# Loading the fourth weight block of each MLP quad once, with its raw copy and its sum alternating between two buffers

A Trainium2 kernel in raw Bass, reviewed for correctness before it was run.

## The reference

~~~python
import math
import jax, jax.numpy as jnp
from jax import lax
import numpy as np
D_MODEL = 2048
BATCH = 1
SEQ = 512
DEPTH = 1
DEC_BATCH = 8
DEC_SEQ = 4
PAST_LEN = 4096
PAGE_SIZE = 128
N_MEM = 256
POOL_WIDTH = D_MODEL // 2
CONV_WIDTH = D_MODEL - POOL_WIDTH
POOL_WINDOWS = (2, 4, 8, 16)
N_POOL_GROUPS = len(POOL_WINDOWS)
POOL_GC = POOL_WIDTH // N_POOL_GROUPS
POOL_BUF = max(POOL_WINDOWS) - 1
CONV_K = 3
CONV_BUF = CONV_K - 1
N_CONV_HEADS = 8
IN_COLS = POOL_WIDTH + 3 * CONV_WIDTH
N_XHEADS = 4
XHEAD_DIM = D_MODEL // N_XHEADS
D_FF = 4 * D_MODEL
EPS = 1e-6
kernel_name = "hymba_pool_conv_memxattn_step"
def _rms(x, g):
    xf = x.astype(jnp.float32)
    y = xf * lax.rsqrt(jnp.mean(xf * xf, axis=-1, keepdims=True) + EPS)
    return (y * g.astype(jnp.float32)).astype(x.dtype)
def _pool_mixer(u_prev, u, pos0, w_pool, pool_scale):
    Bn, L, _ = u.shape
    ext = jnp.concatenate([u_prev, u], axis=1).astype(jnp.float32)
    cs = jnp.concatenate([jnp.zeros((Bn, 1, POOL_WIDTH), jnp.float32),
                          jnp.cumsum(ext, axis=1)], axis=1)
    end = cs[:, POOL_BUF + 1:POOL_BUF + 1 + L]
    pos = pos0 + jnp.arange(L)
    outs = []
    for g, w in enumerate(POOL_WINDOWS):
        sl = slice(g * POOL_GC, (g + 1) * POOL_GC)
        start = cs[:, POOL_BUF + 1 - w:POOL_BUF + 1 - w + L, sl]
        count = jnp.minimum(w, pos + 1).astype(jnp.float32)[None, :, None]
        mean = (end[..., sl] - start) / count
        d = (mean - u[..., sl].astype(jnp.float32)).astype(u.dtype)
        outs.append(jnp.einsum('blc,cd->bld', d, w_pool[g]))
    y = jnp.concatenate(outs, axis=-1) * pool_scale
    new_prev = jnp.concatenate([u_prev, u], axis=1)[:, -POOL_BUF:]
    return y, new_prev
def _conv_mixer(conv_prev, bg, cg, v, conv_w):
    L = v.shape[1]
    z = cg * v
    ext = jnp.concatenate([conv_prev, z], axis=1)
    c = conv_w[0] * ext[:, 0:L] + conv_w[1] * ext[:, 1:L + 1] + conv_w[2] * ext[:, 2:L + 2]
    return bg * c, ext[:, -CONV_BUF:]
def _mem_kv(mem, g_mem, w_k, w_v):
    m = _rms(mem, g_mem)
    Bn = mem.shape[0]
    k = (m @ w_k).reshape(Bn, N_MEM, N_XHEADS, XHEAD_DIM)
    v = (m @ w_v).reshape(Bn, N_MEM, N_XHEADS, XHEAD_DIM)
    return k, v
def _cross_attn(h, k, v, w_q, w_o):
    Bn, L, _ = h.shape
    q = (h @ w_q).reshape(Bn, L, N_XHEADS, XHEAD_DIM)
    s = jnp.einsum('blhd,bmhd->bhlm', q, k).astype(jnp.float32) / math.sqrt(XHEAD_DIM)
    p = jax.nn.softmax(s, axis=-1).astype(h.dtype)
    o = jnp.einsum('bhlm,bmhd->blhd', p, v).reshape(Bn, L, D_MODEL)
    return o @ w_o
def _layer(x, mem_k, mem_v, pool_prev, conv_prev, pos0,
           norm_mix, w_in, w_pool, pool_scale, conv_w, w_out,
           norm_attn, w_q, w_o, norm_mlp, w_up, w_down):
    h = _rms(x, norm_mix)
    proj = h @ w_in
    u = proj[..., :POOL_WIDTH]
    bg = proj[..., POOL_WIDTH:POOL_WIDTH + CONV_WIDTH]
    cg = proj[..., POOL_WIDTH + CONV_WIDTH:POOL_WIDTH + 2 * CONV_WIDTH]
    v = proj[..., POOL_WIDTH + 2 * CONV_WIDTH:]
    ya, new_pool = _pool_mixer(pool_prev, u, pos0, w_pool, pool_scale)
    yb, new_conv = _conv_mixer(conv_prev, bg, cg, v, conv_w)
    x = x + jnp.concatenate([ya, yb], axis=-1) @ w_out
    x = x + _cross_attn(_rms(x, norm_attn), mem_k, mem_v, w_q, w_o)
    hm = _rms(x, norm_mlp) @ w_up
    x = x + jnp.square(jax.nn.relu(hm)) @ w_down
    return x, new_pool, new_conv
def setup_inputs(seed: int = 0) -> dict:
    key = jax.random.key(seed)
    ks = jax.random.split(key, 24)
    f = jnp.float32
    n = lambda k, shape, s: jax.random.normal(k, shape, f) * s
    return {
        "x_prompt": n(ks[0], (BATCH, SEQ, D_MODEL), 1.0),
        "x_sample": n(ks[1], (DEC_BATCH, DEC_SEQ, D_MODEL), 1.0),
        "mem_prompt": n(ks[2], (BATCH, N_MEM, D_MODEL), 1.0),
        "cache_mem_k": n(ks[3], (DEPTH, DEC_BATCH, N_MEM, N_XHEADS, XHEAD_DIM), 1.0),
        "cache_mem_v": n(ks[4], (DEPTH, DEC_BATCH, N_MEM, N_XHEADS, XHEAD_DIM), 1.0),
        "state_pool": n(ks[5], (DEPTH, DEC_BATCH, POOL_BUF, POOL_WIDTH), 1.0),
        "state_conv": n(ks[6], (DEPTH, DEC_BATCH, CONV_BUF, CONV_WIDTH), 1.0),
        "norm_mix": 1.0 + n(ks[7], (DEPTH, D_MODEL), 0.05),
        "w_in": n(ks[8], (DEPTH, D_MODEL, IN_COLS), D_MODEL ** -0.5),
        "w_pool": n(ks[9], (DEPTH, N_POOL_GROUPS, POOL_GC, POOL_GC), POOL_GC ** -0.5),
        "pool_scale": 1.0 + n(ks[10], (DEPTH, POOL_WIDTH), 0.05),
        "conv_w": n(ks[11], (DEPTH, CONV_K, CONV_WIDTH), CONV_K ** -0.5),
        "w_out": n(ks[12], (DEPTH, D_MODEL, D_MODEL), D_MODEL ** -0.5),
        "norm_attn": 1.0 + n(ks[13], (DEPTH, D_MODEL), 0.05),
        "norm_mem": 1.0 + n(ks[14], (DEPTH, D_MODEL), 0.05),
        "w_q": n(ks[15], (DEPTH, D_MODEL, D_MODEL), D_MODEL ** -0.5),
        "w_k": n(ks[16], (DEPTH, D_MODEL, D_MODEL), D_MODEL ** -0.5),
        "w_v": n(ks[17], (DEPTH, D_MODEL, D_MODEL), D_MODEL ** -0.5),
        "w_o": n(ks[18], (DEPTH, D_MODEL, D_MODEL), D_MODEL ** -0.5),
        "norm_mlp": 1.0 + n(ks[19], (DEPTH, D_MODEL), 0.05),
        "w_up": n(ks[20], (DEPTH, D_MODEL, D_FF), D_MODEL ** -0.5),
        "w_down": n(ks[21], (DEPTH, D_FF, D_MODEL), D_FF ** -0.5),
        "norm_final": 1.0 + n(ks[22], (D_MODEL,), 0.05),
    }
def reference(x_prompt, x_sample, mem_prompt, cache_mem_k, cache_mem_v, state_pool, state_conv,
              norm_mix, w_in, w_pool, pool_scale, conv_w, w_out,
              norm_attn, norm_mem, w_q, w_k, w_v, w_o,
              norm_mlp, w_up, w_down, norm_final):
    xp, xs = x_prompt, x_sample
    pool_p, conv_p, memk_p, memv_p, pool_s, conv_s = [], [], [], [], [], []
    for l in range(DEPTH):
        lw = (norm_mix[l], w_in[l], w_pool[l], pool_scale[l], conv_w[l], w_out[l],
              norm_attn[l], w_q[l], w_o[l], norm_mlp[l], w_up[l], w_down[l])
        mk, mv = _mem_kv(mem_prompt, norm_mem[l], w_k[l], w_v[l])
        zp = jnp.zeros((xp.shape[0], POOL_BUF, POOL_WIDTH), xp.dtype)
        zc = jnp.zeros((xp.shape[0], CONV_BUF, CONV_WIDTH), xp.dtype)
        xp, npool, nconv = _layer(xp, mk, mv, zp, zc, 0, *lw)
        pool_p.append(npool); conv_p.append(nconv); memk_p.append(mk); memv_p.append(mv)
        xs, spool, sconv = _layer(xs, cache_mem_k[l], cache_mem_v[l], state_pool[l], state_conv[l],
                                  PAST_LEN, *lw)
        pool_s.append(spool); conv_s.append(sconv)
    y_prompt = _rms(xp, norm_final)
    y_sample = _rms(xs, norm_final)
    return (y_prompt, y_sample,
            jnp.stack(pool_p), jnp.stack(conv_p), jnp.stack(memk_p), jnp.stack(memv_p),
            jnp.stack(pool_s), jnp.stack(conv_s))
_drawn_inputs = setup_inputs
def setup_inputs(seed=0):
    import zlib
    import numpy as np
    out = dict(_drawn_inputs(seed))
    spreads = {}
    factors = {'norm_attn': 8.0}
    for name, (base, spread) in spreads.items():
        noise = np.random.default_rng([zlib.crc32(name.encode()), seed]).standard_normal(out[name].shape)
        drawn = base * np.exp(spread * noise) if base else spread * noise
        out[name] = __import__('jax').numpy.asarray(drawn.astype(out[name].dtype))
    for name, factor in factors.items():
        out[name] = (out[name] * factor).astype(out[name].dtype)
    return out
~~~

## The kernel before

This version passed the check below.

Parts that the change does not touch are left out, as marked.

~~~python
import concourse.bass as bass
from concourse import mybir
from contextlib import ExitStack, contextmanager
F32 = mybir.dt.float32
F32R = mybir.dt.float32r
ACT = mybir.ActivationFunctionType
ALU = mybir.AluOpType
AX = mybir.AxisListType
ds = bass.ds
P = 128
D = 2048
KT = D // P
SEQ, NB, DEC = 512, 8, 4
SAMPLE = NB * DEC
TOK = SEQ + SAMPLE
HALF = TOK // 2
CH = 8
MEM = 256
HEADS, HT = 4, 4
HD = HT * P
FF_CHUNKS = 8
WINDOWS = (16, 8, 4, 2)
PAD = 16
POOL_LINE = PAD + SEQ + NB * (PAD + DEC)
POOL_KEEP = 15
CPAD = 2
CONV_LINE = CPAD + SEQ + NB * (CPAD + DEC)
EPS = 1e-6
SCALE = float(HD) ** -0.5
RING = 4
UNIT = 1024
MEM_PIECES = ((0, 2), (2, 4), (4, 8), (8, 12), (12, 16))
G_MIX, G_ATTN, G_MEM, G_MLP, G_FINAL = (KT * n for n in range(5))
POOL_SCALE = 5 * KT
CONV_W = POOL_SCALE + CH
ONES = CONV_W + 3 * CH
IDENT = ONES + P
INV = IDENT + P
OWN = INV + PAD
PARAMS = OWN + 2 * SAMPLE
PHASES = [
# ... lines 42 to 60 left out
COUNTS = ("units", "tiles", "rounded", "values", "b", "a", "squares")
def starts():
    at, out = dict.fromkeys(COUNTS, 0), {}
    for name, *adds in PHASES:
        out[name] = dict(at)
        for key, add in zip(COUNTS, adds):
            at[key] += add
    return out, at
START, TOTAL = starts()
UNITS = TOTAL["units"]
GROUPS = 4
SETS = 4
TURNS = 12
MLP = START["up_0"]["units"]
QUADS = 32
PRODUCTS = 7
SLOT_OF = (2, 3, 0, 1, 2, 3, 0)
FREED_BY = (3, 3, 3, 7, 4, 4, 4)
SOURCE_OF = (0, 1, 0, 4, 2, 1, 3)
SUM_OF = {2: 3, 3: 1, 4: 2, 5: 4}
STAGED_AT = (0, 1, 4, 5, 3, 2, 6)
HK = CH // 2
LAST = ((0, 0), (1, 1), (0, 1), (1, 0))
ORDER = [p // 2 + CH * (p % 2) for p in range(KT)]
RELU_AT = (7, 4, 5, 6)
# ... lines 86 to 89 left out
class Steps:
# ... lines 91 to 100 left out
    @contextmanager
    def loop(self, first, last, each):
        before = self.base + self.n
        with self.eng.Fori(first, last) as i:
            self.base, self.n = before + (i - first) * each, 0
            yield i
            assert self.n == each, (self.n, each)
        self.base, self.n = before + (last - first) * each, 0
def build(nc, weights, x_t, mem_t, params, cache_k, cache_v, pool_state, conv_state,
          y_t, k_t, v_out, pool_new, conv_new):
    ctx = ExitStack()
    with ctx:
# ... lines 113 to 120 left out
        A = at("inner_a", [P, KT, 2, TOK], F32R, a_at)
        B = at("inner_b", [P, CH, 2, TOK], F32R, b_at)
        MEMS = at("mem_split", [P, KT, 2, MEM], F32R, b_at)
        Q = at("queries", [P, KT, TOK], F32, b_at)
        a_half = a_at + CH * 2 * TOK * 4
        MEM_RAW = at("mem_raw", [P, KT, MEM], F32, a_half)
        x_at = room(KT * TOK * 4)
        X = at("residual", [P, KT, TOK], F32, x_at)
        RAW = at("unit_raw", [P, RING, UNIT], F32, room(RING * UNIT * 4))
        WHI = at("unit_high", [P, RING, UNIT], F32R, room(RING * UNIT * 4))
        WLO = at("unit_low", [P, RING, UNIT], F32R, room(RING * UNIT * 4))
        PAR = at("par", [P, PARAMS], F32, room(PARAMS * 4))
        RSTD_AT = room(TOK * 4)
        RSTD = at("rstd", [P, TOK], F32, RSTD_AT)
        SUMS = at("square_sums", [P, TOK], F32, room(TOK * 4))
        RSTDM = at("rstd_mem", [P, MEM + 2], F32, room((MEM + 2) * 4))
        t_at = room(5 * POOL_LINE * 4)
        TA, TB, TC, TD, TE = (at(f"temp_{n}", [P, POOL_LINE], F32, t_at + n * POOL_LINE * 4) for n in range(5))
        PSTATE = at("pool_state_in", [P, 2, NB * PAD], F32, room(2 * NB * PAD * 4))
        PNEW = at("pool_new_out", [P, 2, (NB + 1) * POOL_KEEP], F32, room(2 * (NB + 1) * POOL_KEEP * 4))
        CSTATE = at("conv_state_in", [P, CH, NB * CPAD], F32, room(CH * NB * CPAD * 4))
        cnew_at = room(CH * (NB + 1) * CPAD * 4)
        CNEW = at("conv_new_out", [P, CH, (NB + 1) * CPAD], F32, cnew_at)
        ROWMAX, NEGMAX, ROWSUM, ROWINV = (
            at(name, [P, 12], F32, room(48)) for name in ("row_max", "row_negmax", "row_sum", "row_inv"))
        assert place[0] <= nc.sbuf_usable_end, place[0]
        KV = at("kv_heads", [P, 2, UNIT], F32, a_half)
        CACHE_A = at("cache_ring_a", [P, 2, GROUPS, 512], F32, a_half + 8192)
        PTH = at("probs_turned_high", [P, 2, SEQ], F32R, a_half + 24576)
        PS = at("sample_probs_turned", [P, 2, 2, P], F32, a_half + 28672)
        OS = at("sample_out", [P, 2, HD], F32, a_half + 30720)
# ... lines 152 to 160 left out
        SUMW = at("unit_sum", [P, UNIT], F32, misc_at)
        UP_P1, UP_P6 = X[:, 0, 0:HALF], X[:, 1, 0:HALF]
        PARTIAL = at("partial", [P, 2, HALF], F32, x_at + 8 * TOK * 4)
        SCALE2 = X[:, 2:4, 0:HALF]
        XS = [X[:, 0:2, HALF:TOK], X[:, 2:4, HALF:TOK]]
        HM = at("hidden", [P, CH, HALF], F32, x_at + 4 * TOK * 4)
        SUM0 = at("unit_sum_first", [P, UNIT], F32, t_at + 2 * POOL_LINE * 4)
        STAGE = at("hidden_staged", [P, PRODUCTS, 2, HALF], F32R, x_at + 19584)
        STAGE_END = at("hidden_staged_last", [P, PRODUCTS, 2, HALF], F32R, slots_at[PRODUCTS - 1])
        SQ = at("squares_two", [P, 2, 2, TOK], F32, a_at)
        SQSUM = at("squares_sum", [P, 2, TOK], F32, a_at + 8704)
        RSTDF = at("rstd_final", [P, TOK], F32, a_at + 13056)
        FA, FB, FC = (at(f"final_{n}", [P, TOK], F32, a_at + 15232 + n * TOK * 4) for n in range(3))
        SCALE_E = at("scale_eps", [P, 2, HALF], F32, a_at + 30464)
        SQL = at("squares_last", [P, 4, 2, HALF], F32, a_at + 21760)
        x_kept = nc.dram_tensor("residual_kept", (KT, P, TOK), F32, kind="Internal").ap()
        scale_kept = nc.dram_tensor("scale_kept", (P, 2, HALF), F32, kind="Internal").ap()
        hidden7 = nc.dram_tensor("hidden_kept", (FF_CHUNKS, PRODUCTS, P, HK, 2, HALF), F32, kind="Internal").ap()
        CACHE_T = at("cache_ring_t", [P, 2, GROUPS, 512], F32, t_at)
        CACHE_LOW = at("cache_low_a", [P, SETS, GROUPS, 512], F32, a_at)
        CACHE_B = at("cache_low_b", [P, 2, GROUPS, 512], F32, b_at)
        PROBS = at("probs", [P, 12, MEM], F32, t_at)
        KEYS = at("keys_even", [P, UNIT], F32, t_at + 12288)
        PTL = at("probs_turned_low", [P, 2, SEQ], F32R, t_at + 12288)
        assert cnew_at - t_at >= 16384 and CH * 2 * TOK * 4 >= 34816
        M = ctx.enter_context(nc.psum_tensor("psum_main", [P, 4, 512], F32))
        S = ctx.enter_context(nc.psum_tensor("psum_side", [P, 4, 512], F32))
        def sem(name):
            return ctx.enter_context(nc.semaphore(name))
# ... lines 190 to 219 left out
        tok_ready = [sem(f"tok_ready_{i}") for i in range(PRODUCTS)]
        mlp_raw = [sem(f"mlp_raw_{n}") for n in range(5)]
        mlp_sum = sem("mlp_sum")
        mlp_high = sem("mlp_high")
        mlp_ready = sem("mlp_ready")
        mlp_used = sem("mlp_used")
        act_read = sem("act_read")
# ... lines 227 to 244 left out
        pool_kept = sem("pool_kept")
        pool_stored = [sem(f"pool_stored_{n}") for n in range(2)]
        group_done = sem("group_done")
        conv_loaded = sem("conv_loaded")
        conv_kept = sem("conv_kept")
        conv_stored = sem("conv_stored")
        keys_loaded = [sem(f"keys_loaded_{n}") for n in range(2)]
        values_loaded = [sem(f"values_loaded_{n}") for n in range(2)]
        cache_loaded = [sem(f"cache_loaded_{n}") for n in range(2)]
        cache_v_loaded = [sem(f"cache_v_loaded_{n}") for n in range(2 * SETS)]
        cache_used = sem("cache_used")
        heads_scored = sem("heads_scored")
        negmax_ready = sem("negmax_ready")
        exps = sem("exps")
        probs_ready = sem("probs_ready")
        turned = sem("turned")
        turned_out = sem("turned_out")
        turned_high = sem("turned_high")
        values_high = sem("values_high")
        values_split = sem("values_split")
        os_copied = sem("os_copied")
        pv_done = sem("pv_done")
        dve_steps = sem("dve_steps")
        block = ctx.enter_context(nc.Block())
        def stage(n):
            return STAGE if n < QUADS - 1 else STAGE_END
        def halves(ap):
            return ap.rearrange("p (a b) -> p a b", a=2)
        def pool_map_out(c):
            return (M, S)[c // 2 % 2][:, 2 * (c % 2):2 * (c % 2) + 2, 0:HALF]
        def turned_at(item):
            return item % 2
        def key_place(n):
            return (CACHE_T if n < 2 * SETS else CACHE_A)[:, n % 2]
        def value_place(g, m):
            if g == 0:
                return CACHE_LOW[:, m] if m < SETS else (CACHE_A if m < SETS + 2 else CACHE_B)[:, m % 2]
            return CACHE_B[:, m] if m < 2 else CACHE_A[:, m % 2] if m < SETS else CACHE_LOW[:, m - SETS]
        def unit(name, extra, n):
            u = START[name]["units"] + n
            return extra + u // RING, u % RING
        def later(u, n):
            return u[0] + (u[1] + n) // RING, (u[1] + n) % RING
        def count(u):
            return u[0] * RING + (u[1] + 1)
        @block.sync
        def _(sp):
            def load(turn, s):
                sp.dma_start(RAW[:, s, :], weights[turn * RING + s]).then_inc(raw_loaded[s], 16)
            mem_v = mem_t.rearrange("(k p) m -> p k m", p=P)
            load(0, 0)
            sp.dma_start(PAR[:, :], params).then_inc(par_loaded, 16)
            for n, (k0, k1) in enumerate(MEM_PIECES):
                sp.dma_start(MEM_RAW[:, k0:k1, :], mem_v[:, k0:k1, :]).then_inc(mem_loaded[n], 16)
                if n >= 2:
                    load(0, n - 1)
            first = START["o_proj_1"]["units"]
            with sp.Fori(1, first // RING) as turn:
                for s in range(RING):
                    sp.wait_ge(split_ready, turn * RING + (s + 1 - RING))
                    load(turn, s)
            for u in range(first // RING * RING, MLP):
                sp.wait_ge(split_ready, u + 1 - RING)
                source = u if u < first else first + ORDER[u - first]
                sp.dma_start(RAW[:, u % RING, :], weights[source]).then_inc(raw_loaded[u % RING], 16)
            def blocks(q):
                if q < QUADS:
# ... lines 312 to 315 left out
                u = MLP + c * 4 * CH + 2 * CH + 4 * g
                first = weights[u:u + 2].rearrange("u p n -> p u n")
                second = weights[u + 2:u + 4].rearrange("u p n -> p u n")
                return tuple(w[:, :, n:n + 512] for w in (first, second) for n in (0, 512))
            def into(q, tile):
                return tile if q < QUADS else tile.rearrange("p (u n) -> p u n", u=2)
            for q in range(2 * QUADS):
                w11, w12, w21, w22 = blocks(q)
                if q == 0:
                    sp.wait_ge(split_ready, MLP - 3)
                    sp.dma_start(into(q, RAW[:, 2, :]), w21).then_inc(mlp_raw[2], 16)
                    sp.wait_ge(psum_free, START["o_proj_1"]["tiles"] + 1)
                    sp.dma_start(into(q, SUM0[:, :]), w22).then_inc(mlp_raw[4], 16)
                    sp.wait_ge(split_ready, MLP - 1)
                    sp.dma_start(into(q, RAW[:, 0, :]), w11).then_inc(mlp_raw[0], 16)
                    sp.wait_ge(split_ready, MLP)
                    sp.dma_start(into(q, RAW[:, 1, :]), w12).then_inc(mlp_raw[1], 16)
                    sp.dma_start(into(q, RAW[:, 3, :]), w22).then_inc(mlp_raw[3], 16)
                else:
                    if q == 1:
                        sp.wait_ge(mlp_ready, 5)
                        sp.dma_start(into(q, RAW[:, 2, :]), w21).then_inc(mlp_raw[2], 16)
                    else:
                        sp.wait_ge(mlp_ready, PRODUCTS * (q - 1) + 4)
                        sp.dma_start(into(q, SUMW[:, :]), w22).then_inc(mlp_raw[4], 16)
                    if q > 1:
                        sp.wait_ge(mlp_ready, PRODUCTS * (q - 1) + 5)
                        sp.dma_start(into(q, RAW[:, 2, :]), w21).then_inc(mlp_raw[2], 16)
                    sp.wait_ge(mlp_sum, 4 * q)
                    sp.dma_start(into(q, RAW[:, 0, :]), w11).then_inc(mlp_raw[0], 16)
                    sp.wait_ge(mlp_ready, PRODUCTS * (q - 1) + 6)
                    sp.dma_start(into(q, RAW[:, 1, :]), w12).then_inc(mlp_raw[1], 16)
                    if q == 1:
                        sp.wait_ge(scale_ready, 1)
                        sp.wait_ge(sums_done, 4)
                        sp.dma_start(into(q, SUMW[:, :]), w22).then_inc(mlp_raw[4], 16)
                    sp.wait_ge(mlp_ready, PRODUCTS * q)
                    sp.dma_start(into(q, RAW[:, 3, :]), w22).then_inc(mlp_raw[3], 16)
            y_v = y_t.rearrange("h p t n -> p h t n")
            for h, pieces in ((1, ((0, 4, 1), (4, 8, 2), (8, 12, 3), (12, KT, 6))),
                              (0, ((14, KT, 8), (0, 4, 9), (4, 8, 10), (8, 12, 11), (12, 14, 12)))):
                for t0, t1, count_ready in pieces:
                    sp.wait_ge(y_ready, count_ready)
                    sp.dma_start(y_v[:, h, t0:t1, :], X[:, t0:t1, h * HALF:h * HALF + HALF]).then_inc(y_stored, 16)
            sp.wait_ge(y_stored, 16 * 9)
        @block.gpsimd
        def _(pool):
            x_v = x_t.rearrange("(k p) n -> p k n", p=P)
            pool.wait_ge(mem_loaded[len(MEM_PIECES) - 1], 16)
            def load_x(n):
                pool.dma_start(X[:, 2 * n:2 * n + 2, :], x_v[:, 2 * n:2 * n + 2, :]).then_inc(x_loaded[n], 16)
            load_x(0)
            for n in range(1, 3):
                pool.wait_ge(units_used, 2 * n)
                load_x(n)
            pool.dma_start(CSTATE[:, :, :], conv_state).then_inc(conv_loaded, 16)
            for n in range(2):
                pool.dma_start(PSTATE[:, n, :], pool_state[n]).then_inc(pool_loaded[n], 16)
            for i in range(KT // 2):
                for j in range(2):
                    pool.wait_ge(psum_free, i * 2 + (j + 1))
                    pool.dma_start(k_t[i * 2 + j], (TC, TD)[j][:, 0:MEM]).then_inc(k_stored[j], 16)
# ... lines 378 to 508 left out
        def _(act):
            def convert(u):
                turn, s = u
                act.wait_ge(raw_loaded[s], turn * 16 + 16)
                act.activation(WHI[:, s, :], RAW[:, s, :], ACT.Copy).then_inc(high_ready, 1)
            def convert_next(u):
                act.wait_ge(units_used, count(u))
                convert(later(u, RING))
            def root(n, source):
                act.wait_ge(var_ready, n + 1)
                act.activation(TD[:, 0:source.shape[1]], source, ACT.Abs_reciprocal_sqrt).then_inc(root_ready, 1)
            def square(k, n, source, width):
                act.wait_ge(summed, n - 1)
                act.activation((TA, TB)[k % 2][:, 0:width], source, ACT.Square).then_inc(squared, 1)
            def round_a(t, gain):
                act.activation(A[:, t, 0, :], X[:, t, :], ACT.Identity, scale=PAR[:, gain + t:gain + t + 1]) \
# ... lines 525 to 656 left out
                high_turned(1, 3)
                convert_held(0)
                for c in (4, 5, 6):
                    high_prompt(c)
                high_samples(1)
                high_prompt(7)
                convert_held(1)
            attend(0, [unit("q_proj", 0, n) for n in (30, 31)])
            down("o_proj_0", groups=3)
            for n in (12, 13):
                convert_next(unit("o_proj_0", 0, n))
            attend(1, [unit("o_proj_0", 0, n) for n in (14, 15)])
            s1 = START["o_proj_1"]
            def high(q, i):
                slot, source = SLOT_OF[i], SOURCE_OF[i]
                if i in SUM_OF:
                    act.wait_ge(mlp_sum, 4 * q + SUM_OF[i])
                else:
                    act.wait_ge(mlp_raw[source], 16 * (q + 1))
                before = PRODUCTS * q + i - FREED_BY[i]
                if before >= 0:
                    act.wait_ge(mlp_used, before + 1)
                else:
                    act.wait_ge(units_used, MLP - (2, 1, 4, 3)[slot] + 1)
                raw = RAW[:, source, :] if source < 4 else SUMW[:, :] if q else SUM0[:, :]
                act.activation(WHI[:, slot, :], raw, ACT.Copy).then_inc(mlp_high, 1)
            def high_tokens(i, k, source):
                act.activation(X7[i][:, k, 0, :], source, ACT.Copy).then_inc(tok_high[i], 1)
            def high_first(p):
                act.wait_ge(h_ready, p + 1)
                high_tokens(p % 2, p // 2, X[:, ORDER[p], 0:HALF])
            def high_mixed(k):
                for i, n in ((3, 1), (2, 3)):
                    act.wait_ge(tok_raw, 4 * k + n)
                    high_tokens(i, k, X7RAW[i][:, k, 1, :])
            def high_late(i, g):
                k, later_k = slice(4 * g, 4 * g + 4), slice(CH + 4 * g, CH + 4 * g + 4)
                act.wait_ge(units_used, MLP)
                if i == 6:
                    act.wait_ge(sums_done, 4)
                    act.wait_ge(mlp_ready, 4)
                act.wait_ge(tok_raw, 4 * (4 * g + 4))
                high_tokens(i, k, {4: X[:, k, HALF:TOK], 5: X[:, later_k, HALF:TOK], 6: X[:, later_k, 0:HALF]}[i])
            for p in range(KT):
                if p < KT - RING:
                    convert_next(unit("o_proj_1", 0, p))
                if p == KT - 1:
                    high_first(KT - 2)
                if p >= KT - 3:
# ... lines 706 to 713 left out
            def chain(q):
                return M[:, 2 * (q % 2), 0:HALF] if q < QUADS else M[:, 2 * (q % 2):2 * (q % 2) + 2, 0:HALF]
            def copy_out(q, i, out, source):
                act.wait_ge(mlp_used, PRODUCTS * q + i + 1)
                act.activation(out, source, ACT.Copy).then_inc(act_read, 1)
            def rectify(q, n, count_read, sign):
                act.wait_ge(dve_read, 3 * q + count_read)
# ... lines 721 to 812 left out
        def _(dve):
            steps = Steps(dve, dve_steps)
            def convert(u):
                dve.wait_ge(high_ready, count(u))
                s = u[1]
                dve.tensor_tensor(WLO[:, s, :], RAW[:, s, :], WHI[:, s, :].bitcast(F32), ALU.subtract) \
                    .then_inc(split_ready, 1)
            def convert_next(u):
                convert(later(u, RING))
            def add_squares(k, n, out, width):
                dve.wait_ge(squared, n + 1)
                dve.wait_ge(summed, n)
                dve.tensor_tensor(out[:, 0:width], out[:, 0:width], (TA, TB)[k % 2][:, 0:width], ALU.add) \
                    .then_inc(summed, 1)
            def rstd(n, source, out, flat):
                dve.wait_ge(sums_done, n + 1)
                dve.tensor_scalar(out, source, 1.0 / D, EPS, ALU.mult, ALU.add).then_inc(var_ready, 1)
                width = flat.shape[1]
                y, z = TD[:, 0:width], TE[:, 0:width]
# ... lines 832 to 834 left out
                steps.then(dve.scalar_tensor_tensor(z, z, -0.5, flat, ALU.mult, ALU.mult))
                steps.then(dve.scalar_tensor_tensor(flat, z, 1.5, y, ALU.add, ALU.mult))
            def rstd_tokens(n, squares):
                dve.wait_ge(summed, squares)
# ... lines 839 to 859 left out
            for k in range(CH):
                dve.wait_ge(squared, k + 1)
                if k:
                    dve.wait_ge(summed, k)
                dve.tensor_tensor(TE[:, 0:2 * MEM], TE[:, 0:2 * MEM], (TA, TB)[k % 2][:, 0:2 * MEM], ALU.add) \
                    .then_inc(summed, 1)
                if k == 1:
# ... lines 867 to 871 left out
            s0 = START["k_proj"]
            def key_tile(i, j, more=True, first=False):
                t = i * 4 + j
                if j >= 2 or not isinstance(i, int) or i:
                    dve.wait_ge(k_stored[j % 2], i * 32 + 16 * (j // 2))
                product(unit("k_proj", i * 2, 2 * j + 1))
                dve.tensor_tensor((TC, TD)[j % 2][:, 0:MEM], M[:, j, 0:MEM], RSTDM[:, 0:MEM], ALU.mult) \
                    .then_inc(psum_free, 1)
                if first:
                    convert_next(unit("k_proj", 0, 3))
                low_a(t, t + (s0["rounded"] + 1), G_MIX)
# ... lines 883 to 886 left out
            for j in range(4):
                key_tile(0, j, first=j == 0)
            with dve.Fori(1, 3) as i:
                for j in range(4):
# ... lines 891 to 914 left out
            for c in range(CH):
# ... lines 916 to 931 left out
                dve.tensor_copy(by_row(PNEW[:, c % 2, POOL_KEEP:]), own(TA)[:, :, PAD + DEC - POOL_KEEP:]) \
                    .then_inc(pool_kept, 1)
                total, spare, shift = TA, [TC, TD], 1
                while shift < w:
                    out, lo = spare[0], 2 * shift - 1
                    steps.then(dve.tensor_tensor(out[:, lo:POOL_LINE], total[:, lo:POOL_LINE],
                                                 total[:, lo - shift:POOL_LINE - shift], ALU.add))
                    total, spare, shift = out, spare[::-1], 2 * shift
                if c:
                    dve.wait_ge(b_ready, c)
                steps.then(dve.tensor_tensor(TB[:, 0:w - 1], line(total)[:, 0:w - 1], PAR[:, INV:INV + w - 1],
                                             ALU.mult))
                steps.did(dve.tensor_tensor(TE[:, 0:w - 1], TB[:, 0:w - 1], line(TA)[:, 0:w - 1], ALU.subtract))
                steps.then(dve.scalar_tensor_tensor(TE[:, w - 1:SEQ], line(total)[:, w - 1:], 1.0 / w,
                                                    line(TA)[:, w - 1:], ALU.mult, ALU.subtract))
                dve.scalar_tensor_tensor(by_row(TE[:, SEQ:TOK]), own(total)[:, :, PAD:], 1.0 / w,
                                         own(TA)[:, :, PAD:], ALU.mult, ALU.subtract).then_inc(values, 1)
                convert_next(unit("pool_in", 0, 2 * c + 1))
# ... lines 950 to 961 left out
            def add_to_residual(u, t, j):
                product(u)
                dve.tensor_tensor(halves(X[:, t, :]), M[:, 2 * (j % 2):2 * (j % 2) + 2, 0:HALF],
                                  halves(X[:, t, :]), ALU.add).then_inc(psum_free, 1)
            def down(name, extra=0):
                with dve.Fori(0, 4) as i:
# ... lines 968 to 986 left out
            with steps.loop(0, CH // 2, 16) as i:
                for j in range(2):
# ... lines 989 to 1007 left out
                    steps.then(dve.tensor_scalar(line(TD), line(TC, 2), tap(0), None, ALU.mult))
                    steps.then(dve.scalar_tensor_tensor(line(TD), line(TC, 1), tap(1), line(TD), ALU.mult, ALU.add))
                    steps.then(dve.scalar_tensor_tensor(line(TD), line(TC), tap(2), line(TD), ALU.mult, ALU.add))
                    dve.tensor_copy(by_row(CNEW[:, c, CPAD:]), own(TC)[:, :, DEC:]).then_inc(conv_kept, 1)
                    evacuate(2, TE)
# ... lines 1013 to 1127 left out
                copy_samples_out(1, 1)
                convert_next(held[0])
                low_prompt(4)
                low_prompt(5)
                low_prompt(6)
                low_samples(1)
                low_prompt(7)
                convert_next(held[1])
            attend(0, [unit("q_proj", 0, n) for n in (30, 31)])
            with dve.Fori(0, 3) as i:
                for j in range(4):
                    u = unit("o_proj_0", i, j)
                    add_to_residual(u, i * 4 + j, j)
                    convert_next(u)
            for j in range(4):
                u = unit("o_proj_0", 3, j)
                add_to_residual(u, 12 + j, j)
                if j < 2:
                    convert_next(u)
            attend(1, [unit("o_proj_0", 0, n) for n in (14, 15)])
            s1 = START["o_proj_1"]
            def low(q, i):
                slot, source = SLOT_OF[i], SOURCE_OF[i]
                dve.wait_ge(mlp_high, PRODUCTS * q + i + 1)
                raw = RAW[:, source, :] if source < 4 else SUMW[:, :] if q else SUM0[:, :]
                dve.tensor_tensor(WLO[:, slot, :], raw, WHI[:, slot, :].bitcast(F32), ALU.subtract) \
                    .then_inc(mlp_ready, 1)
            def sum_1(q):
                dve.wait_ge(mlp_raw[2], 16 * (q + 1))
                dve.wait_ge(mlp_raw[4], 16 * (q + 1))
                total = SUMW[:, :] if q else SUM0[:, :]
                dve.tensor_tensor(total, total, RAW[:, 2, :], ALU.add).then_inc(mlp_sum, 1)
            def sum_3(q):
                dve.wait_ge(mlp_raw[0], 16 * (q + 1))
                dve.wait_ge(mlp_sum, 4 * q + 1)
                dve.tensor_tensor(RAW[:, 2, :], RAW[:, 2, :], RAW[:, 0, :], ALU.add).then_inc(mlp_sum, 1)
            def sum_2(q):
                dve.wait_ge(mlp_sum, 4 * q + 2)
                dve.tensor_tensor(RAW[:, 0, :], RAW[:, 0, :], SUMW[:, :] if q else SUM0[:, :], ALU.add).then_inc(mlp_sum, 1)
            def sum_4(q):
                dve.wait_ge(mlp_sum, 4 * q + 3)
                dve.tensor_tensor(RAW[:, 1, :], RAW[:, 1, :], RAW[:, 0, :], ALU.add).then_inc(mlp_sum, 1)
            def normalise_tile(p):
                t = ORDER[p]
                dve.wait_ge(x_spilled[p % 2], 16 * (p // 2 + 1))
                dve.scalar_tensor_tensor(X[:, t, :], X[:, t, :], PAR[:, G_MLP + t:G_MLP + t + 1], RSTD[:, :],
                                         ALU.mult, ALU.mult).then_inc(h_ready, 1)
            def b_block(j, l, k):
                return X[:, CH * j + k, l * HALF:l * HALF + HALF]
            def low_tokens(i, k, n, source=None):
                dve.wait_ge(tok_high[i], n)
                dve.tensor_tensor(X7[i][:, k, 1, :], X7RAW[i][:, k, 1, :] if source is None else source,
                                  X7[i][:, k, 0, :].bitcast(F32), ALU.subtract).then_inc(tok_ready[i], 1)
            def mix_tokens(k):
                t1, t2 = X7RAW[3][:, k, 1, :], X7RAW[2][:, k, 1, :]
                dve.wait_ge(h_ready, 2 * k + 2)
                dve.tensor_tensor(t1, b_block(0, 0, k), b_block(0, 1, k), ALU.subtract).then_inc(tok_raw, 1)
                dve.tensor_tensor(b_block(0, 1, k), b_block(1, 1, k), b_block(0, 1, k), ALU.subtract) \
                    .then_inc(tok_raw, 1)
                dve.wait_ge(tok_raw, 4 * k + 2)
                dve.scalar_tensor_tensor(t2, b_block(0, 1, k), -1.0, b_block(0, 0, k), ALU.mult, ALU.subtract) \
                    .then_inc(tok_raw, 1)
                dve.wait_ge(tok_raw, 4 * k + 3)
# ... lines 1191 to 1241 left out
            def scale_squared():
                dve.wait_ge(sums_done, 4)
                dve.wait_ge(scale_ready, 1)
                for h in range(2):
                    dve.scalar_tensor_tensor(SCALE2[:, h, :], S[:, 1 + 2 * h, 0:HALF], D * EPS, SCALE2[:, h, :],
                                             ALU.add, ALU.mult).then_inc(scale_ready, 1)
            def scale_residual(t):
                dve.wait_ge(xs_loaded[t % 2], 16 * (t // 2 + 1))
# ... lines 1250 to 1256 left out
            def read_up(q, i, n, bank, partial, count_act, sign):
                dve.wait_ge(mlp_used, PRODUCTS * q + i + 1)
                dve.wait_ge(act_read, 4 * q + count_act)
                if q:
                    dve.wait_ge(hid_ready, q)
                    if n >= 2:
                        dve.wait_ge(stage_ready, 2 * q)
                dve.tensor_tensor(HM[:, RELU_AT[n], :], bank, partial, ALU.add).then_inc(dve_read, 1)
            def mix_hidden(n):
                dve.wait_ge(hid_ready, n + 1)
# ... lines 1267 to 1309 left out
            for q in range(1, 2 * QUADS + 1):
# ... lines 1311 to 1314 left out
                if q == 2 * QUADS:
                    for piece in range(3):
# ... lines 1317 to 1319 left out
                        dve.tensor_tensor(SQSUM[:, :, l:l + HALF], SQSUM[:, :, l:l + HALF], SQL[:, piece, :, :],
                                          ALU.add).then_inc(sq_added, 1)
                if q > QUADS:
                    add_down(q - 1, 6, 1, 0, chain(q - 1), ALU.subtract)
                if ahead:
                    low(q, 2)
                if down_q:
                    add_down(q, 0, 0, 0, chain(q), ALU.add)
                if ahead:
                    low(q, 3)
# ... lines 1330 to 1333 left out
                if down_q:
                    add_down(q, 1, 0, 0, b2, ALU.add)
                if ahead:
                    sum_4(q)
                if tail:
                    mix_hidden(n)
                if down_q:
                    add_down(q, 2, 0, 1, chain(q), ALU.add)
                if ahead:
                    low(q, 5)
# ... lines 1344 to 1350 left out
                if 0 <= g < 3:
                    for pair in range(2):
                        if g or pair:
                            dve.wait_ge(sq_made, 2 * g + pair + 1)
                            if 2 * g + pair > 1:
                                dve.wait_ge(sq_added, 2 * g + pair - 1)
                            dve.tensor_tensor(SQSUM[:, :, :], SQSUM[:, :, :], SQ[:, pair, :, :], ALU.add) \
                                .then_inc(sq_added, 1)
                if down_q:
# ... lines 1360 to 1379 left out
                if down_q:
                    add_down(q, 5, 0, 1, b3, ALU.add)
            last_half = lambda h: slice(h * HALF, h * HALF + HALF)
            dve.wait_ge(scale_back, 16)
            def variance(n, h):
                dve.wait_ge(sums_done, 5 + n)
                dve.scalar_tensor_tensor(RSTDF[:, last_half(h)], S[:, h, 0:HALF], 1.0 / D, SCALE_E[:, h, :],
                                         ALU.mult, ALU.add).then_inc(var_ready, 1)
            def newton(n, h):
                half = last_half(h)
# ... lines 1390 to 1394 left out
                steps.then(dve.scalar_tensor_tensor(RSTDF[:, half], FC[:, half], 1.5, FB[:, half],
                                                    ALU.add, ALU.mult))
            def scale_gained(t0, t1, h):
                half = last_half(h)
# ... lines 1399 to 1421 left out
        def _(pe):
            ones, ident = PAR[:, ONES:ONES + P], PAR[:, IDENT:IDENT + P]
            def split_products(outs, weights_at, inner, first, last):
                passes = [(WHI, 0), (WHI, 1), (WLO, 0)]
                for n, (w, part) in enumerate(passes):
                    for out, moving in zip(outs, inner(part)):
                        ins = pe.matmul(out, weights_at(w), moving, start=first and n == 0,
                                        stop=last and n == len(passes) - 1)
                return ins
            def multiply(u, m, tiles, k0, first, last, ready=None):
                pe.wait_ge(split_ready, count(u))
                outs = [M[:, 2 * m + h, 0:HALF] for h in range(2)]
                for kk in range(CH):
# ... lines 1435 to 1437 left out
                    ins = split_products(
                        outs, lambda w: w[:, u[1], cols],
                        lambda part: [tiles[:, k0 + kk, part, h * HALF:h * HALF + HALF] for h in range(2)],
                        first and kk == 0, last and kk == CH - 1)
                ins.then_inc(units_used, 1)
            def up_tile(name, extra, n, t, ready=None, between=None):
# ... lines 1444 to 1448 left out
                multiply(unit(name, extra, n + 1), m, A, CH, False, True, ready)
            def up(name, tiles, extra=0, t0=None, first=0):
                t0 = START[name]["tiles"] if t0 is None else t0
                with pe.Fori(first, tiles // 2) as i:
                    for j in range(2):
                        up_tile(name, i + extra, 2 * j, i * 2 + j + t0)
# ... lines 1455 to 1524 left out
            for j in range(2):
                pe.wait_ge(v_staged, 6 + 2 * j)
                up_tile("pool_in", 0, 2 * j, START["pool_in"]["tiles"] + j)
            up("pool_in", CH, first=1)
            s0 = START["pool_map"]
            pe.wait_ge(var_ready, 2)
# ... lines 1531 to 1574 left out
            for i in range(1, 6):
                query_pair(i)
                if i >= 2:
                    for n in (2 * i - 4, 2 * i - 3):
                        h = n // SETS
                        pe.wait_ge(psum_free, START["q_proj"]["tiles"] + HT * (h + 1))
                        keys_of_caches(h, n % SETS)
            up("q_proj", KT, first=6)
            def attend(g):
                s = START[f"attend_{g}"]
# ... lines 1585 to 1708 left out
            def product(q, i, out, start):
                slot = SLOT_OF[i]
                pe.wait_ge(mlp_ready, PRODUCTS * q + i + 1)
                for m in range(1 if q < QUADS else 2):
                    bank = out if q < QUADS else out[:, m, :]
# ... lines 1714 to 1848 left out
def kernel(**inputs):
# ... lines 1850 to 1854 left out
    args = [nc.dram_tensor(name, a.shape, F32, kind="ExternalInput").ap() for name, a in arrays.items()]
    outs = {"y_t": (2, P, KT, HALF), "k_t": (KT, P, MEM), "v_out": (4, 2, P, 512),
            "pool_new": (CH, P, (NB + 1) * POOL_KEEP), "conv_new": (P, CH, (NB + 1) * CPAD)}
    args += [nc.dram_tensor(name, shape, F32, kind="ExternalOutput").ap() for name, shape in outs.items()]
# ... lines 1859 to 1870 left out
~~~

## The change

Each MLP quad fetched block `w22` from DRAM twice: once into `SUMW`, where `sum_1` added `w21` in place, and once into `RAW[:, 3, :]` for product 6. The change fetches it once for every quad after the first. `place_22(q)` holds the raw block and `place_1(q)` takes the sum, and the two buffers swap roles with the parity of `q`, so the old sum buffer receives the next raw block. This removes one weight DMA per quad and the wait on `mlp_ready` that guarded it; quad 0 keeps its two loads because it uses `SUM0`.

~~~diff
--- before.py
+++ after.py
@@ -265,8 +265,12 @@
         os_copied = sem("os_copied")
         pv_done = sem("pv_done")
         dve_steps = sem("dve_steps")
         block = ctx.enter_context(nc.Block())
+        def place_22(q):
+            return SUMW[:, :] if q % 2 else RAW[:, 3, :]
+        def place_1(q):
+            return RAW[:, 3, :] if q % 2 else SUMW[:, :] if q else SUM0[:, :]
         def stage(n):
             return STAGE if n < QUADS - 1 else STAGE_END
         def halves(ap):
             return ap.rearrange("p (a b) -> p a b", a=2)
@@ -336,9 +340,9 @@
                         sp.wait_ge(mlp_ready, 5)
                         sp.dma_start(into(q, RAW[:, 2, :]), w21).then_inc(mlp_raw[2], 16)
                     else:
                         sp.wait_ge(mlp_ready, PRODUCTS * (q - 1) + 4)
-                        sp.dma_start(into(q, SUMW[:, :]), w22).then_inc(mlp_raw[4], 16)
+                        sp.dma_start(into(q, place_22(q)), w22).then_inc(mlp_raw[3], 16)
                     if q > 1:
                         sp.wait_ge(mlp_ready, PRODUCTS * (q - 1) + 5)
                         sp.dma_start(into(q, RAW[:, 2, :]), w21).then_inc(mlp_raw[2], 16)
                     sp.wait_ge(mlp_sum, 4 * q)
@@ -347,11 +351,9 @@
                     sp.dma_start(into(q, RAW[:, 1, :]), w12).then_inc(mlp_raw[1], 16)
                     if q == 1:
                         sp.wait_ge(scale_ready, 1)
                         sp.wait_ge(sums_done, 4)
-                        sp.dma_start(into(q, SUMW[:, :]), w22).then_inc(mlp_raw[4], 16)
-                    sp.wait_ge(mlp_ready, PRODUCTS * q)
-                    sp.dma_start(into(q, RAW[:, 3, :]), w22).then_inc(mlp_raw[3], 16)
+                        sp.dma_start(into(q, place_22(q)), w22).then_inc(mlp_raw[3], 16)
             y_v = y_t.rearrange("h p t n -> p h t n")
             for h, pieces in ((1, ((0, 4, 1), (4, 8, 2), (8, 12, 3), (12, KT, 6))),
                               (0, ((14, KT, 8), (0, 4, 9), (4, 8, 10), (8, 12, 11), (12, 14, 12)))):
                 for t0, t1, count_ready in pieces:
@@ -677,9 +679,9 @@
                 if before >= 0:
                     act.wait_ge(mlp_used, before + 1)
                 else:
                     act.wait_ge(units_used, MLP - (2, 1, 4, 3)[slot] + 1)
-                raw = RAW[:, source, :] if source < 4 else SUMW[:, :] if q else SUM0[:, :]
+                raw = RAW[:, source, :] if source < 3 else place_22(q) if source == 3 else place_1(q)
                 act.activation(WHI[:, slot, :], raw, ACT.Copy).then_inc(mlp_high, 1)
             def high_tokens(i, k, source):
                 act.activation(X7[i][:, k, 0, :], source, ACT.Copy).then_inc(tok_high[i], 1)
             def high_first(p):
@@ -1148,23 +1150,27 @@
             s1 = START["o_proj_1"]
             def low(q, i):
                 slot, source = SLOT_OF[i], SOURCE_OF[i]
                 dve.wait_ge(mlp_high, PRODUCTS * q + i + 1)
-                raw = RAW[:, source, :] if source < 4 else SUMW[:, :] if q else SUM0[:, :]
+                raw = RAW[:, source, :] if source < 3 else place_22(q) if source == 3 else place_1(q)
                 dve.tensor_tensor(WLO[:, slot, :], raw, WHI[:, slot, :].bitcast(F32), ALU.subtract) \
                     .then_inc(mlp_ready, 1)
             def sum_1(q):
                 dve.wait_ge(mlp_raw[2], 16 * (q + 1))
-                dve.wait_ge(mlp_raw[4], 16 * (q + 1))
-                total = SUMW[:, :] if q else SUM0[:, :]
-                dve.tensor_tensor(total, total, RAW[:, 2, :], ALU.add).then_inc(mlp_sum, 1)
+                if q == 0:
+                    dve.wait_ge(mlp_raw[4], 16)
+                    first = SUM0[:, :]
+                else:
+                    dve.wait_ge(mlp_raw[3], 16 * (q + 1))
+                    first = place_22(q)
+                dve.tensor_tensor(place_1(q), first, RAW[:, 2, :], ALU.add).then_inc(mlp_sum, 1)
             def sum_3(q):
                 dve.wait_ge(mlp_raw[0], 16 * (q + 1))
                 dve.wait_ge(mlp_sum, 4 * q + 1)
                 dve.tensor_tensor(RAW[:, 2, :], RAW[:, 2, :], RAW[:, 0, :], ALU.add).then_inc(mlp_sum, 1)
             def sum_2(q):
                 dve.wait_ge(mlp_sum, 4 * q + 2)
-                dve.tensor_tensor(RAW[:, 0, :], RAW[:, 0, :], SUMW[:, :] if q else SUM0[:, :], ALU.add).then_inc(mlp_sum, 1)
+                dve.tensor_tensor(RAW[:, 0, :], RAW[:, 0, :], place_1(q), ALU.add).then_inc(mlp_sum, 1)
             def sum_4(q):
                 dve.wait_ge(mlp_sum, 4 * q + 3)
                 dve.tensor_tensor(RAW[:, 1, :], RAW[:, 1, :], RAW[:, 0, :], ALU.add).then_inc(mlp_sum, 1)
             def normalise_tile(p):
~~~

## The check

The check is the build for the chip, then a run in the instruction-level simulator with its race detector on. The run must end, and the outputs must be finite and agree with the reference within bounds. The ways it can end:

A. it passes
B. a data race: two accesses to the same memory (SBUF, PSUM or DRAM) that nothing orders, a PSUM bank conflict among them
C. a semaphore race: a wait that different increments can meet, or an increment or clear that is not ordered with a wait and can change what the wait sees
D. deadlock or hang: instructions wait on each other for ever, whether the build finds the cycle, the simulator stops, or the run times out
E. NaN or inf turns up in an output or on the way
F. wrong values: finite, but they differ from the reference by more than the check allows
G. a read of memory that was never written or still holds another tile's data, or an access out of bounds
H. the build refuses the kernel: no space, an operand or instruction that the hardware rules do not allow, or a check of the builder such as low-precision accumulation
I. the chip stops the program with an error

## The review, before the run

**Buffer rotation.** For q ≥ 2, `place_22(q)` equals `place_1(q-1)`: RAW3 for even q, SUMW for odd q. Its old readers are `high(q-1,3)`, `low(q-1,3)` and `sum_2(q-1)`. SP waits for `PRODUCTS * (q - 1) + 4`, which is `low(q-1,3)`. That follows `high(q-1,3)` through `mlp_high`. It follows `sum_2(q-1)` because `high(q-1,2)` waits for `mlp_sum` 4(q-1)+3. Safe.

**Destination of sum_1.** `place_1(q)` equals `place_22(q-1)`, last read by `high(q-1,6)` and `low(q-1,6)`. Nothing in `sum_1` waits for those reads. The removed wait on `PRODUCTS * q` used to protect RAW3. Now only the vector queue's program order is left, so `sum_1(q)` must at least be issued after `low(q-1,6)`. Those lines are left out. That order is natural, because `w21` is requested only after `low(q-1,4)`. With the opposite order this would be a data race.

**Other reads.** `high` and `low` both pick `place_22` for source 3 and `place_1` for source 4. `sum_2` reads `place_1(q)` behind `mlp_sum` 4q+2. Quad 0 still finds its sum in SUM0 and raw `w22` in RAW3. Shapes, dtypes and values are unchanged.

**SUMW at q = 1.** The DMA keeps its waits on `scale_ready` and `sums_done`, so the earlier contents of that space are as protected as before.

**Counts.** `mlp_raw[3]` gets 16 per quad from quad 0 on, and the waits ask for 16(q+1). `mlp_raw[4]` gets 16 once and is awaited once. The totals agree, and no new wait cycle appears.

**Order of the increments on mlp_raw[3].** For q ≥ 1 the next load follows `low(q,3)`, which follows `sum_1(q)` and its wait for 16(q+1). The DMAs are therefore strictly ordered, and the later wait in `high(q,6)` has one meaning.

The first pair is different. DMA A is quad 0's load into RAW3. DMA B is quad 1's load into SUMW, which now also increments `mlp_raw[3]`.
- `sum_1(0)` waits for `mlp_raw[2]` and `mlp_raw[4]`, not `mlp_raw[3]`. The only quad 0 wait on A is `act.wait_ge(mlp_raw[source], 16 * (q + 1))` in `high(0,6)`, with value 16.
- Before B, SP has waited for `mlp_ready` 6, which is `low(0,5)`, then `scale_ready` 1 and `sums_done` 4. `low(0,5)` does not depend on `high(0,6)`.
- Before the change, quad 1's increment of `mlp_raw[3]` came after `wait_ge(mlp_ready, 7)`, hence after `low(0,6)` and `high(0,6)`. That wait is gone.

So A and B can both be outstanding on one semaphore while ACT waits for 16. B's increments could meet that wait with A's data not landed. The Trainium skill, page "DMA: Bandwidth & Descriptors", says DMAs in flight need separate semaphores, because completions from the 16 engines can fill each other's count. Issuing both from SP does not order their completion. In simulated time A probably lands long before, but no observed wait proves it.

The one escape is a hidden producer of `scale_ready` or `sums_done` that runs after `high(0,6)`. The old code placed the SUMW load before its wait for `mlp_ready` 7, which suggests those conditions were expected before `low(0,6)`.

**Least trusted place.** The q == 1 load that now increments `mlp_raw[3]`, followed by the unseen position of `sum_1(q)` relative to `low(q-1,6)`.

A 0.32, B 0.14, C 0.45, D 0.03, E 0.01, F 0.03, G 0.01, H 0.01, I 0.00

Forecast: C

## The result

The version failed with a semaphore race.

~~~text
SemaphoreRace: SP (I-239) increments semaphore 154:mlp_raw_3 from 16 to 32 and is not ordered after Activation (I-2321)'s wait for it >= 16, which can be met by SP (I-230) (incremented it to 16) and also by this update: on hardware the wait may pass after either.
~~~

## The repair

A later version passed the same check. Against the failing version:

~~~diff
--- before.py
+++ after.py
@@ -260,18 +260,20 @@
         turned = sem("turned")
         turned_out = sem("turned_out")
         turned_high = sem("turned_high")
         values_high = sem("values_high")
         values_split = sem("values_split")
         os_copied = sem("os_copied")
         pv_done = sem("pv_done")
         dve_steps = sem("dve_steps")
         block = ctx.enter_context(nc.Block())
+        def landed_22(q):
+            return (mlp_raw[4], 16 * (q // 2 + 2)) if q % 2 else (mlp_raw[3], 16 * (q // 2 + 1))
         def place_22(q):
             return SUMW[:, :] if q % 2 else RAW[:, 3, :]
         def place_1(q):
             return RAW[:, 3, :] if q % 2 else SUMW[:, :] if q else SUM0[:, :]
         def stage(n):
             return STAGE if n < QUADS - 1 else STAGE_END
         def halves(ap):
             return ap.rearrange("p (a b) -> p a b", a=2)
         def pool_map_out(c):
@@ -335,30 +337,30 @@
                     sp.wait_ge(split_ready, MLP)
                     sp.dma_start(into(q, RAW[:, 1, :]), w12).then_inc(mlp_raw[1], 16)
                     sp.dma_start(into(q, RAW[:, 3, :]), w22).then_inc(mlp_raw[3], 16)
                 else:
                     if q == 1:
                         sp.wait_ge(mlp_ready, 5)
                         sp.dma_start(into(q, RAW[:, 2, :]), w21).then_inc(mlp_raw[2], 16)
                     else:
                         sp.wait_ge(mlp_ready, PRODUCTS * (q - 1) + 4)
-                        sp.dma_start(into(q, place_22(q)), w22).then_inc(mlp_raw[3], 16)
+                        sp.dma_start(into(q, place_22(q)), w22).then_inc(mlp_raw[3 + q % 2], 16)
                     if q > 1:
                         sp.wait_ge(mlp_ready, PRODUCTS * (q - 1) + 5)
                         sp.dma_start(into(q, RAW[:, 2, :]), w21).then_inc(mlp_raw[2], 16)
                     sp.wait_ge(mlp_sum, 4 * q)
                     sp.dma_start(into(q, RAW[:, 0, :]), w11).then_inc(mlp_raw[0], 16)
                     sp.wait_ge(mlp_ready, PRODUCTS * (q - 1) + 6)
                     sp.dma_start(into(q, RAW[:, 1, :]), w12).then_inc(mlp_raw[1], 16)
                     if q == 1:
                         sp.wait_ge(scale_ready, 1)
                         sp.wait_ge(sums_done, 4)
-                        sp.dma_start(into(q, place_22(q)), w22).then_inc(mlp_raw[3], 16)
+                        sp.dma_start(into(q, place_22(q)), w22).then_inc(mlp_raw[3 + q % 2], 16)
             y_v = y_t.rearrange("h p t n -> p h t n")
             for h, pieces in ((1, ((0, 4, 1), (4, 8, 2), (8, 12, 3), (12, KT, 6))),
                               (0, ((14, KT, 8), (0, 4, 9), (4, 8, 10), (8, 12, 11), (12, 14, 12)))):
                 for t0, t1, count_ready in pieces:
                     sp.wait_ge(y_ready, count_ready)
                     sp.dma_start(y_v[:, h, t0:t1, :], X[:, t0:t1, h * HALF:h * HALF + HALF]).then_inc(y_stored, 16)
             sp.wait_ge(y_stored, 16 * 9)
         @block.gpsimd
         def _(pool):
@@ -667,18 +669,20 @@
             down("o_proj_0", groups=3)
             for n in (12, 13):
                 convert_next(unit("o_proj_0", 0, n))
             attend(1, [unit("o_proj_0", 0, n) for n in (14, 15)])
             s1 = START["o_proj_1"]
             def high(q, i):
                 slot, source = SLOT_OF[i], SOURCE_OF[i]
                 if i in SUM_OF:
                     act.wait_ge(mlp_sum, 4 * q + SUM_OF[i])
+                elif source == 3:
+                    act.wait_ge(*landed_22(q))
                 else:
                     act.wait_ge(mlp_raw[source], 16 * (q + 1))
                 before = PRODUCTS * q + i - FREED_BY[i]
                 if before >= 0:
                     act.wait_ge(mlp_used, before + 1)
                 else:
                     act.wait_ge(units_used, MLP - (2, 1, 4, 3)[slot] + 1)
                 raw = RAW[:, source, :] if source < 3 else place_22(q) if source == 3 else place_1(q)
                 act.activation(WHI[:, slot, :], raw, ACT.Copy).then_inc(mlp_high, 1)
@@ -1154,19 +1158,20 @@
                 raw = RAW[:, source, :] if source < 3 else place_22(q) if source == 3 else place_1(q)
                 dve.tensor_tensor(WLO[:, slot, :], raw, WHI[:, slot, :].bitcast(F32), ALU.subtract) \
                     .then_inc(mlp_ready, 1)
             def sum_1(q):
                 dve.wait_ge(mlp_raw[2], 16 * (q + 1))
                 if q == 0:
                     dve.wait_ge(mlp_raw[4], 16)
                     first = SUM0[:, :]
                 else:
-                    dve.wait_ge(mlp_raw[3], 16 * (q + 1))
+                    dve.wait_ge(*landed_22(q))
+                    dve.wait_ge(mlp_ready, PRODUCTS * q)
                     first = place_22(q)
                 dve.tensor_tensor(place_1(q), first, RAW[:, 2, :], ALU.add).then_inc(mlp_sum, 1)
             def sum_3(q):
                 dve.wait_ge(mlp_raw[0], 16 * (q + 1))
                 dve.wait_ge(mlp_sum, 4 * q + 1)
                 dve.tensor_tensor(RAW[:, 2, :], RAW[:, 2, :], RAW[:, 0, :], ALU.add).then_inc(mlp_sum, 1)
             def sum_2(q):
                 dve.wait_ge(mlp_sum, 4 * q + 2)
                 dve.tensor_tensor(RAW[:, 0, :], RAW[:, 0, :], place_1(q), ALU.add).then_inc(mlp_sum, 1)
~~~

## Which parts matter

Each of these was run through the same check:

- only the part of the repair at lines 355 to 355 (from `sp.dma_start(into(q, place_22(q)), w22).then_inc(mlp_raw[3], 16)`) of the failing version: deadlocked ("DeadlockException: Deadlock detected! / simulate(): machine quiescent with 7 timeline(s) still parked — deadlock: /   core 0 I-15762: parked on SemWait { wait: SyncWait { sync_type: semaphore, id: 160, ant_name: Some("act_read"), wait_mode: sem_ge_imm, wait_value: Some(5), wait_reg: None }, receive_overhead_ns: 12 }")
- the repair without its part at lines 344 to 344 (from `sp.dma_start(into(q, place_22(q)), w22).then_inc(mlp_raw[3], 16)`) of the failing version: deadlocked ("DeadlockException: Deadlock detected! / simulate(): machine quiescent with 8 timeline(s) still parked — deadlock: /   core 0 I-16111: parked on SemWait { wait: SyncWait { sync_type: semaphore, id: 161, ant_name: Some("dve_read"), wait_mode: sem_ge_imm, wait_value: Some(8), wait_reg: None }, receive_overhead_ns: 12 }")
- the repair without its part at lines 676 to 676 (from `else:`) of the failing version: deadlocked ("DeadlockException: Deadlock detected! / simulate(): machine quiescent with 7 timeline(s) still parked — deadlock: /   core 0 I-16111: parked on SemWait { wait: SyncWait { sync_type: semaphore, id: 161, ant_name: Some("dve_read"), wait_mode: sem_ge_imm, wait_value: Some(8), wait_reg: None }, receive_overhead_ns: 12 }")
- the repair without its part at lines 1163 to 1163 (from `dve.wait_ge(mlp_raw[3], 16 * (q + 1))`) of the failing version: deadlocked ("DeadlockException: Deadlock detected! / simulate(): machine quiescent with 7 timeline(s) still parked — deadlock: /   core 0 I-15762: parked on SemWait { wait: SyncWait { sync_type: semaphore, id: 160, ant_name: Some("act_read"), wait_mode: sem_ge_imm, wait_value: Some(5), wait_reg: None }, receive_overhead_ns: 12 }")
- only the part of the repair at lines 269 to 269 (from `def place_22(q):`) of the failing version: failed with a semaphore race, as before
- only the part of the repair at lines 344 to 344 (from `sp.dma_start(into(q, place_22(q)), w22).then_inc(mlp_raw[3], 16)`) of the failing version: failed with a semaphore race, as before

## Why

**The fault.** The change moves quad 1's only load of `w22` onto `mlp_raw[3]`. The same edit deletes `sp.wait_ge(mlp_ready, PRODUCTS * q)`, which used to precede the `mlp_raw[3]` load of every quad after the first.

Quad 0 still loads `RAW[:, 3, :]` and raises `mlp_raw[3]` from 0 to 16. In the printed code one place waits for 16: `act.wait_ge(mlp_raw[source], 16 * (q + 1))` in `high(0, 6)`, since `SOURCE_OF[6]` is 3. `sum_1(0)` waits for `mlp_raw[2]` and `mlp_raw[4]` instead.

SP posts quad 1's load, which raises `mlp_raw[3]` from 16 to 32, after these waits:
- `mlp_ready` 5, `mlp_sum` 4 and `mlp_ready` 6, the last being `low(0, 5)`;
- `scale_ready` 1 and `sums_done` 4.

None of these follows `high(0, 6)`. Before the change, `mlp_ready` 7 did, through `low(0, 6)` and its wait for `mlp_high` 7. The message matches: the update from 16 to 32 is "not ordered after" ACT's wait for 16, and either increment can meet that wait.

**What the repair does.** It splits the loads by parity: even quads use `mlp_raw[3]`, odd quads `mlp_raw[4]`. Quad 1's load now raises `mlp_raw[4]` from 16 to 32, after `sum_1(0)` consumed its 16. The next update of `mlp_raw[3]` is quad 2's. It follows `mlp_ready` 11, hence `low(0, 6)` and `high(0, 6)`. This is a cure: the next increment of either semaphore can no longer arrive before the wait for the earlier value has passed.

**What the runs of parts say.**
- `landed_22` alone, or the split of the loads for q ≥ 2 alone, leaves the race. Quad 1's line is the source.
- Changing quad 1's line alone ends in deadlock. SP waits for `mlp_ready` 11 before it posts quad 2's `w22`. On DVE, `sum_1(1)` comes before `low(1, 3)`, which makes `mlp_ready` 11. `sum_1(1)` waits for `mlp_raw[3]` 32, which only quad 2's load now supplies. So DVE waits for SP and SP for DVE. Leaving out the part in `sum_1` gives the same cycle.
- Without the split for q ≥ 2, quad 3's load goes to `mlp_raw[3]`, while `landed_22(3)` asks for `mlp_raw[4]` 48, which never comes.
- Without the part in `high`, `high(2, 6)` asks for `mlp_raw[3]` 48. That is quad 4's load, which SP posts after `mlp_ready` 25, `low(3, 3)`. DVE reaches `low(3, 3)` only after `low(2, 6)`, which needs `high(2, 6)`.

The new counts must therefore change together at both loads and both waits.

**Not settled.** The added `dve.wait_ge(mlp_ready, PRODUCTS * q)` in `sum_1` shares its part with the `landed_22` wait, so no run isolates it. It concerns reuse of `place_1(q)`, not the reported semaphore. Because the repair passes, `sum_1(q)` must stand after `low(q-1, 6)` on DVE, or DVE would wait for itself.

In the failing version, later quads can also post the next increment before `high(q, 6)` waits. There `sum_1(q)` has already seen the earlier increment, so the data has landed. Restoring only a wait for `mlp_ready` 7 before quad 1's load would order the reported pair; whether the version would then pass was not run.

## On a chip

It could do harm: if quad 0's load were still short on some DMA engines when quad 1's load completed on others, the count could reach 16 early and `high(0, 6)` would convert stale bytes of `RAW[:, 3, :]`. This rests on the Trainium skill, "DMA: Bandwidth & Descriptors", which reports stale reads measured on trn2 when two DMAs in flight share a semaphore. SP's intervening waits make such an overlap unlikely here, and nothing shown measures it for this kernel.

## The review in hindsight

The review forecast C and named the exact pair: quad 0's load into RAW3, quad 1's load into SUMW, and ACT's wait for 16 in `high(0,6)`. The deciding step was asking what the deleted wait for `mlp_ready` 7 had ordered, then finding that `mlp_ready` 6 reaches only `low(0,5)`. It left open that `scale_ready` or `sums_done` might come after `high(0,6)`; the message rules that out as an ordering.

Its second doubt, the place of `sum_1(q)` relative to `low(q-1,6)`, is settled as to program order. The passing repair makes `sum_1(q)` wait on DVE for `mlp_ready` 7q, which works only if `low(q-1,6)` stands earlier. Whether the check needs that added wait as well is not shown.

One step rests on the order of the DMAs alone: "The DMAs are therefore strictly ordered, and the later wait in high(q,6) has one meaning." The DMAs are ordered as it says and the data is safe there, because `sum_1(q)` has already seen the increment. The next increment is not ordered after that wait by any printed line, only after the increment that the wait counts.

## What to carry to other kernels

When a change moves a DMA onto a semaphore that another load already uses, find every wait for the earlier value and check that the new DMA is issued only after each of them has passed, or at least after a wait has seen the increment that they count. Do the same for a deleted wait: list what it ordered besides the buffer it visibly protected. First and second trips need their own trace, since here quad 0 lacked the `mlp_raw[3]` wait in `sum_1` that later quads have. If loads are then split over two semaphores, change the counts at every producer and consumer together; each partial split run here that rerouted a load or changed a wait either deadlocked or kept the race.
